# A change to a kernel

A Trainium2 kernel in Tile. Each change is traced through the code before it is run; then its result is given, and at the end why.

## The inputs

From the reference program:

~~~python
D_MODEL = 1024
BATCH = 1
SEQ = 512
DEPTH = 2
N_META = 16
Q_BLOCK = 128
GROUP_HEAD_DIM = 64
D_MIX = D_MODEL
ATTN_HEADS = 8
ATTN_HEAD_DIM = 64
D_ATTN = ATTN_HEADS * ATTN_HEAD_DIM
D_CONV = D_MIX // 4
D_SC = D_MIX - D_ATTN - D_CONV
CONV_KERNEL = 31
SC_KERNEL = 3
D_FF = 2816
FFN_KERNEL = 3
RMS_EPS = 1e-6
LN_EPS = 1e-5
IN_SPLITS = (D_ATTN, D_ATTN, D_ATTN, ATTN_HEADS,
             D_CONV, D_CONV,
             D_SC, D_SC, D_SC)
D_IN = sum(IN_SPLITS)
NEG_INF = -1e30
kernel_name = "hymba_style_fox_conformer_shortconv_hybrid"
_drawn_inputs = setup_inputs
def setup_inputs(seed: int = 0) -> dict:
    key = jax.random.key(seed)
    ks = jax.random.split(key, 20)
    f32 = jnp.float32
    def nrm(k, shape, scale):
        return jax.random.normal(k, shape, f32) * scale
    def gain(k, shape):
        return 1.0 + 0.05 * jax.random.normal(k, shape, f32)
    x = jax.random.normal(ks[0], (BATCH, SEQ, D_MODEL), f32)
    meta_tokens = nrm(ks[1], (N_META, D_MODEL), 1.0)
    col_scale = np.ones((D_IN,), np.float32)
    f0 = 3 * D_ATTN
    col_scale[f0:f0 + ATTN_HEADS] = 0.1
    w_in = nrm(ks[2], (DEPTH, D_MODEL, D_IN), D_MODEL ** -0.5) * jnp.asarray(col_scale)
    b_forget = jax.random.uniform(ks[3], (DEPTH, ATTN_HEADS), f32, 3.0, 6.0)
    return {
        "x": x,
        "meta_tokens": meta_tokens,
        "mix_pre_g": gain(ks[4], (DEPTH, D_MODEL)),
        "mix_post_g": gain(ks[5], (DEPTH, D_MODEL)),
        "w_in": w_in,
        "b_forget": b_forget,
        "a_dw_w": nrm(ks[6], (DEPTH, CONV_KERNEL, D_CONV), CONV_KERNEL ** -0.5),
        "a_dw_b": nrm(ks[7], (DEPTH, D_CONV), 0.02),
        "a_ln_g": gain(ks[8], (DEPTH, D_CONV)),
        "a_ln_b": nrm(ks[9], (DEPTH, D_CONV), 0.02),
        "a_pw_w": nrm(ks[10], (DEPTH, D_CONV, D_CONV), D_CONV ** -0.5),
        "sc_conv_w": nrm(ks[11], (DEPTH, SC_KERNEL, D_SC), SC_KERNEL ** -0.5),
        "head_g": gain(ks[12], (DEPTH, D_MIX)),
        "w_out": nrm(ks[13], (DEPTH, D_MIX, D_MODEL), D_MIX ** -0.5),
        "ffn_pre_g": gain(ks[14], (DEPTH, D_MODEL)),
        "ffn_post_g": gain(ks[15], (DEPTH, D_MODEL)),
        "ffn_w_up": nrm(ks[16], (DEPTH, D_MODEL, 2 * D_FF), D_MODEL ** -0.5),
        "ffn_conv_w": nrm(ks[17], (DEPTH, FFN_KERNEL, 2 * D_FF), FFN_KERNEL ** -0.5),
        "ffn_w_down": nrm(ks[18], (DEPTH, D_FF, D_MODEL), D_FF ** -0.5),
    }
def setup_inputs(seed=0):
    import zlib
    import numpy as np
    out = dict(_drawn_inputs(seed))
    spreads = {}
    factors = {'a_ln_b': 4.381}
    for name, (base, spread) in spreads.items():
        noise = np.random.default_rng([zlib.crc32(name.encode()), seed]).standard_normal(out[name].shape)
        drawn = base * np.exp(spread * noise) if base else spread * noise
        out[name] = __import__('jax').numpy.asarray(drawn.astype(out[name].dtype))
    for name, factor in factors.items():
        out[name] = (out[name] * factor).astype(out[name].dtype)
    return out
~~~

## The kernel

This version passes the check below. Parts that the changes do not touch are left out, as marked.

~~~python
from collections import deque
from contextlib import ExitStack
import concourse.bass as bass
import concourse.tile as tile
from concourse import mybir
from concourse._compat import with_exitstack
from concourse.masks import make_identity, make_upper_triangular
F32 = mybir.dt.float32
F32R = mybir.dt.float32r
BF16 = mybir.dt.bfloat16
AF = mybir.ActivationFunctionType
ALU = mybir.AluOpType
P = 128
D = 1024
KD = D // P
L = 528
N_META = 16
H = L // 2
DEPTH = 2
# ... lines 20 to 29 left out
SPLIT = {"w_out": 4, "ffn_w_down": 6}
FIRST = {"w_out": 4, "ffn_w_down": 6}
# ... lines 32 to 54 left out
def chunk_list():
    out = []
    for l in range(DEPTH):
# ... lines 58 to 62 left out
        for kind, j in mixer_steps():
# ... lines 64 to 73 left out
            elif kind == "pw":
                out.append(("a_pw_w", l, 0, 2, [(0, 256)]))
        for m in range(KD):
            out.append(("w_out", l, 0, KD, [(P * m, P)]))
# ... lines 78 to 84 left out
            f0 += n
    return out
def chunk_cols(c):
    return sum(n for _, n in c[4])
def wide_ids(chunks):
    out = set(range(1, FIRST["ffn_w_down"]))
# ... lines 91 to 97 stand in the diff
    return out
SC_COL = {"sc_c": C_SC, "sc_x": C_SX, "sc_b": C_SB}
def mixer_steps():
    return [("sc_c", 0), ("sc_x", 0), ("v", 0), ("q", 0), ("k", 0), ("sc_b", 0), ("q", 1), ("k", 1), ("q", 2),
            ("k", 2), ("v", 1), ("q", 3), ("k", 3), ("sc_c", 1), ("pw", 0), ("sc_x", 1), ("sc_b", 1)]
class Tok:
    def __init__(self, time=None):
        self.time = time
class Slot:
    def __init__(self):
        self.users, self.open, self.buf = [], True, None
    def use(self, *toks):
        self.users += toks
    def close(self, *toks):
        self.users += toks
        self.open = False
    @property
    def time(self):
        if self.open or any(u.time is None for u in self.users):
            return None
        return max((u.time for u in self.users), default=0.0)
class Ring:
    def __init__(self, bufs, taken=()):
        bufs = range(bufs) if isinstance(bufs, int) else bufs
        self.slots = deque(Slot() for _ in range(len(bufs) - len(taken)))
        for i, t in zip(bufs, self.slots):
            t.buf = i
            t.close()
        self.slots.extend(taken)
    def take(self, slot):
        slot.buf = self.slots.popleft().buf
        self.slots.append(slot)
class When:
    def __init__(self, get):
        self.get = get
    @property
    def time(self):
        toks = self.get()
        return None if toks is None else Flow.ready(toks)
class Soonest:
# ... lines 138 to 140 left out
    def time(self):
        return min((t for w in self.waits if (t := w.time) is not None), default=None)
class Head:
# ... lines 144 to 146 left out
    def time(self):
        return self.ring.slots[0].time
class Flow:
# ... lines 150 to 159 left out
    def op(self, eng, us, fn, after=(), prio=1, lat=0.0, takes=()):
        tok = Tok()
        self.n += 1
        waits = list(after) + [Head(r) for r, _ in takes]
# ... lines 164 to 166 left out
    def mm(self, us):
        self.pe += us
        return Tok(self.pe + 0.17)
    def thread(self, gen, first=False):
        self.threads.insert(0 if first else len(self.threads), [gen, [Tok(self.pe)]])
    def grab(self, ring, slot=None, *more):
        while True:
            for r in (ring, *more):
                t = r.slots[0].time
                if t is not None and t <= self.pe:
                    slot = slot or Slot()
# ... lines 178 to 181 left out
    def ready(waits, least=0.0):
        out = least
        for w in waits:
            t = w.time
            if t is None:
# ... lines 187 to 189 left out
    def settled(self):
        return all(t[0] in self.lasting for t in self.threads) and all(o[0] >= 2 for ops in self.pend.values() for o in ops)
    def run(self, stop=None):
        while True:
            if stop is not None and stop():
                return
            best = None
            for eng, ops in self.pend.items():
                can = [(r + self.HOP, o) for o in ops if (r := self.ready(o[4], o[7])) is not None]
                if can:
                    start = max(self.free[eng], min(r for r, _ in can))
                    o = min((o[0], r, o[1], o) for r, o in can if r <= start)[3]
                    if o[0] >= self.yields:
                        soon = [(r, q[0], q[1], q) for r, q in can if q[0] < o[0] - 0.5 and r < start + 0.6 * o[2]]
                        if soon:
                            start, _, _, o = min(soon)
                    if best is None or start < best[0]:
                        best = (start, eng, o)
            can = [(r, i) for i, t in enumerate(self.threads) if (r := self.ready(t[1])) is not None]
            if can:
                start = max(self.pe, min(r for r, _ in can))
                if best is None or start < best[0]:
                    best = (start, None, self.threads[min(i for r, i in can if r <= start)])
            if best is None:
                assert not self.threads and not any(self.pend.values()), "nothing can go on"
                return
            start, eng, o = best
            self.now = start
            if eng is not None:
                self.pend[eng].remove(o)
                _, _, us, fn, _, tok, lat, _, takes = o
                for r, slot in takes:
                    r.take(slot)
                fn()
                self.free[eng] = start + us
                tok.time = start + us + lat
                continue
            self.pe = max(self.pe, start)
            try:
                y = next(o[0])
            except StopIteration:
                self.threads.remove(o)
                continue
            o[1] = [Tok(0.0)] if y is None else [Tok(self.pe + y)] if isinstance(y, float) else y
# ... lines 234 to 246 left out
def tile_hybrid_trunk(ctx: ExitStack, tc: tile.TileContext, xT, wflat, pv_d, out):
# ... lines 248 to 250 left out
    def T(pool, shape, dt, tag, bufs=None):
        uid[0] += 1
        kw = {} if bufs is None else {"bufs": bufs}
        return pool.tile(list(shape), dt, tag=tag, name=f"{tag}_{uid[0]}", **kw)
    const = ctx.enter_context(tc.tile_pool(name="const", bufs=1))
    keep = ctx.enter_context(tc.tile_pool(name="keep", bufs=1))
    wp = ctx.enter_context(tc.tile_pool(name="wp", bufs=3))
    PE, ACT = mybir.EngineType.PE, mybir.EngineType.Activation
    DVE, POOL = mybir.EngineType.DVE, mybir.EngineType.Pool
# ... lines 260 to 267 stand in the diff
            i = PAIRS[n_pairs[0] % 2]
            n_pairs[0] += 1
        return psum[:, i:i + 2]
    pvs = []
    for l in range(DEPTH):
        pv = T(const, [P, NPV], F32, f"pv{l}")
        (nc.gpsimd if l else nc.sync).dma_start(pv, pv_d[l])
        pg = T(const, [P, NGAIN], F32, f"pg{l}")
        nc.vector.tensor_scalar_mul(pg, pv[:, :NGAIN], -0.5)
        pvs.append((pv, pg))
    ident_r = T(const, [P, P], F32R, "ident_r")
# ... lines 279 to 306 left out
    flow = Flow()
# ... lines 308 to 318 left out
    dram = ctx.enter_context(tc.tile_pool(name="dram", bufs=1, space=bass.MemoryType.DRAM))
    h_dram = T(dram, [P, KD, L], F32, "h_dram")
    g_dram = [T(dram, [2, HEADS, L], F32, f"g_dram{l}") for l in range(DEPTH)]
    chunks = chunk_list()
    offs = []
    o = 0
    for c in chunks:
# ... lines 326 to 329 left out
    wide = wide_ids(chunks)
    wx = [None]
    pw_place = [None]
    def wtile(i, tag):
        if chunks[i][0] == "a_pw_w":
            if tag == "whi":
                pw_place[0] = pw_place[0]()
            n = chunks[i][3] * chunk_cols(chunks[i])
            return pw_place[0][:, :n] if tag == "whi" else pw_place[0][:, n:2 * n]
        return T(wx[0], [P, WCHUNK], F32R, tag) if i in wide else T(wp, [P, CHUNK], F32R, tag)
    def prep_one():
        i = wpos[0]
        if i >= len(chunks):
            return
        wpos[0] += 1
        kn, n = chunks[i][3], chunk_cols(chunks[i])
# ... lines 346 to 352 left out
    ahead = [i for i, c in enumerate(chunks) if c[1] == DEPTH - 1 and c[0] == "w_in"]
# ... lines 354 to 356 left out
    for i in ahead:
        sz = chunks[i][3] * chunk_cols(chunks[i])
        due.extend([(i, 0, sz)] if sz <= WCHUNK else [(i, 0, sz // 2), (i, sz // 2, sz)])
    def split_ahead():
# ... lines 361 to 363 left out
        sz = chunks[i][3] * chunk_cols(chunks[i])
# ... lines 365 to 371 left out
    def prefetch(n):
        while wpos[0] < len(chunks):
# ... lines 374 to 382 left out
    def act(us, fn, *after, **kw):
        return flow.op("act", us, fn, after, **kw)
    def dve(us, fn, *after, **kw):
        return flow.op("dve", us, fn, after, **kw)
    def gp(us, fn, *after, **kw):
        return flow.op("pool", us, fn, after, **kw)
    def dma(out, in_, *after, **kw):
        return flow.op("sp", 0.35, lambda: nc.sync.dma_start(out, in_), after, **kw)
    class Early:
# ... lines 392 to 426 stand in the diff
    raws = Ring(3)
    split = {"rot": Ring(3), "wide": Ring(WIDE), "pw": [Ring(1) for _ in range(DEPTH)]}
    coming = deque()
    fetched, filled = [], []
    def plan_begins():
        flow.now = flow.pe = max([flow.now, flow.pe] + list(flow.free.values()))
        p_rings()
        while ready:
            i, w = ready.popleft()
            coming.append((i, Block(w)))
        for kind, n in (("rot", 3), ("wide", WIDE)):
            split[kind] = Ring(n, [b.slot for i, b in coming if (i in wide) == (kind == "wide")])
    def plan_ends():
        flow.run()
        while coming:
            i, b = coming.popleft()
            ready.append((i, b.w))
    def plan_w(limit, prio=2):
        for i in range(wpos[0], min(limit, len(chunks))):
            plan_block(i, prio)
        wpos[0] = max(wpos[0], min(limit, len(chunks)))
    behind = []
    def plan_block(i, prio):
        kn, n = chunks[i][3], chunk_cols(chunks[i])
# ... lines 451 to 453 left out
        slot = Slot()
        queue = "wdma" if i >= FIRST["ffn_w_down"] else "sp"
        def bring(to, src):
# ... lines 457 to 459 left out
            flow.free["pool"] = max(flow.free.get("pool", 0.0), flow.now) + GP_DMA
# ... lines 461 to 471 left out
        ring = split["pw"][chunks[i][1]] if chunks[i][0] == "a_pw_w" else split["wide" if i in wide else "rot"]
        if i in home:
            def fetch():
                ws = wtile(i, "whi"), wtile(i, "wlo")
                for t, d in zip(ws, (home[i][0], home[i][1])):
                    bring(t[:, :sz].bitcast(F32), d[:, :sz])
                b.w = tuple(t[:, :sz].rearrange("p (k n) -> p k n", n=n) for t in ws)
            b.tok = flow.op(queue, 2 * dma_us(sz), fetch, filled, prio=prio, lat=dma_lat(sz), takes=[(ring, b.slot)])
            fetched[:] = [b.tok]
            coming.append((i, b))
# ... lines 482 to 487 left out
        b.tok = dve(dve_us(sz), low, a, prio=prio)
        slot.close(b.tok)
        coming.append((i, b))
    def blocks_w(n):
        return [coming.popleft()[1] for _ in range(n)]
    def flow_w():
        b = blocks_w(1)[0]
        yield [b.tok]
        return b
    def mm3(dst, w, ks, rhs, start=True, stop=True, cols=slice(None)):
        n = len(ks)
        for i, k in enumerate(ks):
            for p, (a, b) in enumerate(((0, 0), (0, 1), (1, 0))):
                for hf, d in dst.items():
                    nc.tensor.matmul(d, lhsT=w[a][:, k, cols],
                                     rhs=rhs(b, k, hf),
                                     start=start and i == 0 and p == 0,
                                     stop=stop and i == n - 1 and p == 2)
# ... lines 506 to 510 left out
    class First:
        def __init__(self, rhs, n, at):
            self.rhs, self.n, self.at = rhs, n, at
            self.ws, self.ps, self.tok = [], {}, {}
            self.slot = {(hf, i): Slot() for hf in range(2) for i in range(max(FIRST.values()))}
        def alone(self, hf, both, *ids):
            slots = [(yield from flow.grab(pring[0]["mm" if both else "s"], self.slot[hf, ids[0]]))]
# ... lines 518 to 526 left out
        def steps(self, hf, *group):
            items = [i for b in group for i in b[1:]]
            yield [self.ws[i].tok for i in items]
            for both, *ids in group:
                if both is None:
                    for i in ids:
                        slot = yield from flow.grab(pring[0]["n"], self.slot[hf, i])
                        self.ps[hf, i] = psum[:, slot.buf, :self.n[hf]]
                    continue
                slot = yield from flow.grab(pring[0]["mm" if both else "s"], self.slot[hf, ids[0]])
                t = mmt(slot.buf) if both else psum[:, slot.buf]
                for j, i in enumerate(ids):
                    self.ps[hf, i] = t[:, j, :self.n[hf]] if both else t[:, :self.n[hf]]
            for k in range(KD):
                yield [When(lambda: self.at.get((hf, k - k % 2)))]
                for i in items:
                    mm3({hf: self.ps[hf, i]}, self.ws[i].w, [k], self.rhs, start=k == 0, stop=k == KD - 1)
                    tok = flow.mm(3 * mm_us(self.n[hf]))
                    if k == KD - 1:
                        self.tok[hf, i] = tok
                        if hf:
                            self.ws[i].slot.close(tok)
                yield
# ... lines 550 to 592 left out
        def factor(self, key, n, out=None):
# ... lines 594 to 633 left out
    def pre_norm(norms, key, hg, hg_at, a, z, at, hf, prio):
# ... lines 635 to 637 left out
        def pair(k, prio):
# ... lines 639 to 647 left out
    def post_norm(norms, key, nkey, h, h_at, a, z, yp, g, g_next, at, hf, prio, out_at, y_out, on_pe=()):
# ... lines 649 to 652 left out
        for k in on_pe:
            if k:
                slots = []
# ... lines 656 to 658 left out
            else:
                slots = [(yield from flow.grab(pring[0]["mm"]))]
# ... lines 661 to 665 left out
        def pair(k, prio):
# ... lines 667 to 694 left out
        for k in on_pe:
            yield [scaled[k // 2]]
            t, slots = sums[k]
# ... lines 698 to 715 left out
        def gated(self, hf, j, tok, rz=None, rz_at=None):
# ... lines 717 to 733 left out
    def mixer(l, ypool, first, close_first, spans, front, rz0_at):
# ... lines 735 to 740 left out
        if not begun_front:
            front = Front(ms.enter_context(tc.tile_pool(name=f"mq{l}", bufs=1, reuse_waits="tile")), first)
        mq = front.pool
        mp = ms.enter_context(tc.tile_pool(name=f"mp{l}", bufs=1, reuse_waits="tile"))
        y, y_at = {}, {}
        early = Early(spans, y, y_at)
# ... lines 747 to 763 left out
        def renorm(k):
            c = half_sl(0)
            hi, lo = uhi[:, k:k + 2, c], ulo[:, k:k + 2, c]
            box, slot = {}, Slot()
            def whole():
                box["t"] = two(T(mp, [P, L], F32, "yta", 2))
# ... lines 770 to 772 left out
            d = dve(dve_us(2 * H), lambda: nc.vector.tensor_mul(
                box["t"], box["t"], rz0.unsqueeze(1).to_broadcast([P, 2, H])), d, rz0_at[0], prio=1)
# ... lines 775 to 778 left out
        un, renormed = Ring(2), []
        def firsts():
            for j in range(2):
                if j:
                    yield [gated_at[0, j]]
                yield from first.steps(1, (True if j else None, 2 * j, 2 * j + 1))
# ... lines 785 to 787 left out
            yield from first.steps(1, (True, 4, 5))
        if not begun_front:
            for j in range(2):
                gated(0, j, first.tok[0, 2 * j + 1], rz0, rz0_at[0])
            for k in range(0, KD, 2):
                renorm(k)
        flow.thread(firsts())
        flow.run(lambda: not flow.threads)
        sc, sc_at = {}, {}
        def sc_c(j):
            t = sc[j] = T(mq, [P, L], F32, "sccx")
            def use(hf, ps, tok, rz=None):
                c = half_sl(hf)
                if rz is not None:
# ... lines 802 to 829 left out
        def sc_b(j):
            t = sc[j]
            def use(hf, ps, tok):
# ... lines 833 to 835 left out
                if hf:
                    flow.thread(sc_norm(j), True)
                return [d]
            return use
        evacs = []
        for i, make in ((4, sc_c), (5, sc_x)):
            use = make(0)
            for hf in range(2):
# ... lines 844 to 851 stand in the diff
            return psum[:, slot.buf], slot
        def proj(use):
            blk = yield from flow_w()
            w = blk.w
            for hf in range(2):
                d, slot = yield from bank("mm")
                d = d[:, :H]
                for k in range(KD):
                    mm3({hf: d}, w, [k], u_rhs, start=k == 0, stop=k == KD - 1)
                    tok = flow.mm(3 * mm_us(H))
# ... lines 862 to 867 left out
        def ytiles(i):
            return (T(ypool, [P, L], F32R, f"yhi{i}"), T(ypool, [P, L], F32R, f"ylo{i}"))
        def rsq(x, slot, eps, tok, prio=1):
            mine = Slot()
            box = {}
            us = act_us(H)
            def ln():
                box["r"], box["t"] = (T(mp, [P, H], F32, f"rs_{i}", 2) for i in "rt")
# ... lines 876 to 885 left out
        def head_norm(i, yt, hf, x, slot, eps, tok):
# ... lines 887 to 896 left out
            y_at[i, hf] = [g, d]
            return d
        def plain_head_norm(i, yt, sq, toks, waits=()):
# ... lines 900 to 902 left out
            for hf in range(2):
                yield [sqs[hf]]
                ps, slot = yield from bank("acc","mm")
                nc.tensor.matmul(ps[:, :H], lhsT=bd, rhs=sq[:, half_sl(hf)], start=True, stop=True)
                out.append(head_norm(i, yt, hf, ps[:, :H], slot, RMS_EPS, flow.mm(4 * mm_us(H))))
# ... lines 908 to 910 left out
            sq = T(mq, [P, L + 2], F32, "cxp")[:, :L]
            yield from plain_head_norm(6 + j, sc[j], sq, [sc_at[j, "b", hf] for hf in range(2)])
            sc_done[j] = True
        sc_done = {}
        fx = T(ap, [P, 5, HEADS], F32, "fx")
# ... lines 916 to 922 stand in the diff
        nc.gpsimd.affine_select(out=causal[:, 400 - P:], in_=causal[:, 400 - P:], compare_op=ALU.is_ge, fill=NEG, base=0,
                                pattern=[[-1, P]], channel_multiplier=1)
        kh = [[T(ap, [P, L], F32R, f"k{i}{p}") for p in range(2)] for i in range(4)]
        qh = [[T(ap, [P, L], F32R, f"q{i}{p}") for p in range(2)] for i in range(4)]
        def rows(hd):
# ... lines 928 to 937 left out
        g_hl = [T(mp, [P, L], F32, "sq", 2)[:HEADS].bitcast(F32R) for _ in range(2)]
# ... lines 939 to 942 left out
        def v_proj(j):
# ... lines 944 to 959 left out
            for b in range(5):
                n = min(P, L - P * b)
                ps, slot = yield from bank("mm")
                for k in range(KD):
# ... lines 964 to 969 left out
                    tok = flow.mm(3 * mm_us(nw))
# ... lines 971 to 978 left out
            if nw > 256:
                flow.thread(forget_gate(fs), True)
        def forget_gate(toks):
# ... lines 982 to 993 left out
            ps, slot = yield from bank("s1")
# ... lines 995 to 997 left out
            g = dve(0.25, lambda ps=ps: nc.vector.tensor_copy(gt.rearrange(flat), ps[:, :5 * HEADS]), flow.mm(0.9), prio=0)
# ... lines 999 to 1001 left out
            for b0, b1 in ((0, 3), (3, 5)):
                ps, slot = yield from bank("s1")
# ... lines 1004 to 1084 left out
        def maxima():
            for hd in range(HEADS):
                yield [When(lambda: k_at.get(hd)), When(lambda: q_at[hd] if hd // 2 in k2_at else None),
                       When(lambda: gate_at.get(hd))] + ([When(lambda: begun.get(hd - 1))] if hd else [])
                q1, k1 = qh[hd % 4][0], kh[hd % 4][0]
                mcol = T(mp, [P, 6], F32R, "mcol", 2)
                col_at = []
                for b, (qs, n) in enumerate(QB):
                    end = qs + n
                    pieces = [(0, end)] if end <= 512 else [(0, H), (H, end)]
                    for i, (a, z) in enumerate(pieces):
                        s, slot = yield from bank("s1")
                        s = s[:n, :z - a]
                        nc.tensor.matmul(s, lhsT=q1[:, qs:end], rhs=k1[:, a:z], start=True, stop=True)
                        tok = flow.mm(mm_us(z - a, n))
                        last = z == end
                        def reduce(s=s, n=n, a=a, z=z, last=last, i=i, b=b):
                            junk = T(mp, [P, 400], BF16, "junk")
                            c0 = 400 - P + n - (z - a) if last else 0
                            nc.vector.tensor_tensor_reduce(
                                junk[:n, :z - a], in0=s, in1=causal[:n, c0:c0 + z - a], scale=1.0,
                                scalar=-3e38 if i == 0 else mcol[:n, 5:6].bitcast(F32), op0=ALU.add, op1=ALU.max,
                                accum_out=mcol[:n, b:b + 1] if last else mcol[:n, 5:6])
                        d = dve(dve_us(z - a) + 0.08, reduce, tok, prio=0)
                        slot.close(d)
                        yield
                    col_at.append(d)
                mrow = rows(hd)[2]
                at = []
                for group in (QB[:4], QB[4:]):
                    yield [col_at[QB.index(g)] for g in group]
                    ps, slot = yield from bank("s1")
                    c0, c1 = group[0][0], group[-1][0] + group[-1][1]
                    for qs, n in group:
                        b = QB.index((qs, n))
                        nc.tensor.matmul(ps[:1, qs - c0:qs - c0 + n], lhsT=mcol[:n, b:b + 1],
                                         rhs=ident_r[:n, :n], start=True, stop=True)
                    tok = flow.mm(0.07 * len(group))
                    at.append(act(act_us(c1 - c0), lambda ps=ps, c0=c0, c1=c1: nc.scalar.activation(
                        q1[mrow, c0:c1], ps[:1, :c1 - c0], AF.Copy, scale=-1.0), tok, prio=0))
                    slot.close(at[-1])
                    yield
                max_at[hd] = at
        begun = {}
        p_slot, p_box, p_at = {}, {}, {}
        def logits(hd, b, s0, s1):
# ... lines 1131 to 1134 left out
            st, slot = yield from bank("st")
# ... lines 1136 to 1169 left out
        def weighing():
            flat = slice(N_META, L)
            for pr in range(HEADS // 2):
                pair = (2 * pr, 2 * pr + 1)
# ... lines 1174 to 1190 left out
                one = lambda hd: root
# ... lines 1192 to 1203 left out
                waits = norm_at.get(pr - 2, [zero])
# ... lines 1205 to 1220 left out
        def exponentials():
            for hd in range(HEADS):
                yield [When(lambda: max_at.get(hd)), When(lambda: q2_at.get(hd))]
                for b in range(5):
                    spans = [(0, N_META), (N_META, L)] if b == 0 else [(P * b, L)]
                    for s0, s1 in spans:
                        tok = yield from logits(hd, b, s0, s1)
                        begun[hd] = [tok]
                        if b == 4:
                            st_at[hd] = [tok]
                        yield
        def att_norms():
            for pr in range(HEADS // 2):
                yield [When(lambda: acc_at.get(pr))]
                yt, sq = att[pr]
                toks, out = [], []
                for hf in range(2):
                    ps, slot = yield from bank("s1")
                    nc.tensor.matmul(ps[:, :H], lhsT=bd, rhs=sq[:, half_sl(hf)], start=True, stop=True)
                    toks.append(flow.mm(4 * mm_us(H)))
                    out.append(head_norm(pr, yt, hf, ps[:, :H], slot, 0.0, toks[-1]))
                    yield
                norm_at[pr] = out + toks
        def conv_tail(blk):
# ... lines 1245 to 1250 left out
            for hf in range(2):
                c = half_sl(hf)
                ps, slot = yield from bank("acc","mm")
                for j in range(2):
                    nc.tensor.matmul(ps[:, :H], lhsT=om_c, rhs=conv[j][:, c], start=j == 0, stop=j == 1)
                tok = flow.mm(8 * mm_us(H))
# ... lines 1257 to 1276 left out
            for hf in range(2):
                c = half_sl(hf)
                yield [at[hf, 0], at[hf, 1]]
                ps, slot = yield from bank("acc","mm")
                for j in range(2):
                    nc.tensor.matmul(ps[:, :H], lhsT=om_c, rhs=sq[j][:, c], start=j == 0, stop=j == 1)
                box, mine, e = rsq(ps[:, :H], slot, LN_EPS, flow.mm(8 * mm_us(H)))
# ... lines 1284 to 1288 left out
            for m in range(2):
                yield ends
                yt = T(mq, [P, L], F32, "cacc", 2)
                for hf in range(2):
                    ps, slot = yield from bank("acc","mm")
                    mm3({hf: ps[:, :H]}, w, range(2), lambda b, k, hf: a2[k][b][:, half_sl(hf)],
                        cols=slice(P * m, P * (m + 1)))
                    tok = flow.mm(6 * mm_us(H))
# ... lines 1297 to 1301 left out
            for m in range(2):
                sq = T(mq, [P, L + CK - 1], F32, "apad", 2)[:, :L]
                flow.thread(plain_head_norm(4 + m, yts[m], sq, [got[m, hf] for hf in range(2)]), True)
        def fill():
            for kind, j in mixer_steps()[2:]:
                if kind == "v":
                    yield from v_proj(j)
                elif kind == "q":
                    yield from q_proj(j)
                elif kind == "k":
                    yield from k_proj(j)
                elif kind == "pw":
                    blk = yield from flow_w()
                    flow.thread(conv_tail(blk), True)
                else:
                    if j == 1 and kind == "sc_c":
                        yield [When(lambda: [zero] if 0 in sc_done else None)]
                    yield from proj({"sc_c": sc_c, "sc_x": sc_x, "sc_b": sc_b}[kind](j))
        over = set()
# ... lines 1321 to 1341 stand in the diff
        out_at = {}
        def evac(m, hf, src, tok, slot):
            a, z = spans[hf]
            d = yp[:, m:m + 2, a:z]
            if merge:
                e = dve(dve_us(2 * n[hf]), lambda: nc.vector.tensor_add(d, d, src), tok, prio=0)
                slot.close(e)
                a = norms.square(("y", hf), m, d, n[hf], e, prio=0)
                y_out[hf, m] = [act(act_us(n[hf]) + 0.06, lambda i=i: nc.scalar.activation(
                    d[:, i, :], d[:, i, :], AF.Copy, scale=gpost[:, m + i:m + i + 1]), a, prio=0.6 * hf) for i in range(2)] if GA else []
                return
            es = [act(act_us(n[hf]) + 0.06, lambda i=i: nc.scalar.activation(
                d[:, i, :], src[:, i, :], AF.Copy, scale=gpost[:, m + i:m + i + 1]), tok, prio=0) for i in range(2)]
            slot.close(norms.square(("y", hf), m, src, n[hf], tok, prio=0), *es)
            y_out[hf, m] = es
        y_out = {}
        rz0_at = []
        alone = merge and first is None
        if alone:
            norms.alone["y", 1] = 1
        def evac_alone(m, i, src, tok):
            hf = 1
            a, z = spans[hf]
            d = yp[:, m + i, a:z]
            e = dve(dve_us(n[hf]), lambda: nc.vector.tensor_add(d, d, src), tok, prio=0)
            b = norms.square_alone(("y", hf), 1 + i, d, n[hf], e, prio=0)
            y_out.setdefault((hf, m), []).append(act(act_us(n[hf]) + 0.06, lambda: nc.scalar.activation(
                d, d, AF.Copy, scale=gpost[:, m + i:m + i + 1]), b, prio=0.6))
            return e
        def products():
# ... lines 1372 to 1380 stand in the diff
                            continue
                        slots = []
                        for _ in range(2):
                            slots.append((yield from flow.grab(pring[0]["mm"])))
                        t = [mmt(x.buf) for x in slots]
                        for group in (ks[:-1], ks[-1:]):
                            for h in range(2):
                                for i in range(2):
                                    yield [ws[i].tok]
                                    for k in group:
                                        yield y_at(k)
                                        mm3({h: t[h][:, i, :n[h]]}, ws[i].w, [k], rhs, start=k == ks[0], stop=k == ks[-1])
                                        tok = flow.mm(3 * mm_us(n[h]))
                                        yield
                                if k == ks[-1]:
                                    evac(0, h, t[h][:, :, :n[h]], tok, slots[h])
                        for b in ws[:2]:
                            b.slot.close(tok)
                        continue
                    for m in range(m0, z, 2):
                        slot = yield from flow.grab(pring[0]["mm"])
                        t = mmt(slot.buf)
                        es = []
                        for i in range(2):
                            b = ws[m + i]
                            yield [b.tok]
                            for k in ks:
                                yield y_at(k)
                                mm3({hf: t[:, i, :n[hf]]}, b.w, [k], rhs, start=k == ks[0], stop=k == ks[-1])
                                tok = flow.mm(3 * mm_us(n[hf]))
# ... lines 1411 to 1417 left out
                        else:
                            evac(m, hf, t[:, :, :n[hf]], tok, slot)
        def ends(hf):
            a, z = spans[hf]
            raw = first is not None and not (merge and hf)
            yield from post_norm(norms, ("y", hf), None if first is None else ("h", hf), h, [] if merge else list(h_at.values()), a, z, yp,
                                 gpost if merge and not GA else None, gpre if raw else None, first and first.at, hf, hf, out_at, y_out, (0, 2) if alone and hf else ())
            if first is None:
                for k in range(0, KD, 2):
                    dma(out[:, k:k + 2, a - N_META:z - N_META], h[:, k:k + 2, a:z], out_at[hf, k])
            elif merge:
                for k in range(0, KD, 4):
                    dma(h_dram[:, k:k + 4, a:z], h[:, k:k + 4, a:z], out_at[hf, k], out_at[hf, k + 2])
                if raw:
                    yield from norms.factor(("h", hf), n[hf], out=rz0)
                    rz0_at.append(norms.sums["h", hf]["r_at"])
                    return
                hg_at = {(hf, k): gained(h, yp, a, z, k, gpre, out_at[hf, k], hf + 0.05 + 0.01 * k) for k in range(0, KD, 2)}
                yield from pre_norm(norms, ("h", hf), yp, hg_at, a, z, first.at, hf, hf)
            else:
                yield from norms.factor(("h", hf), n[hf], out=rz[:, a:z])
                scaled(hf, norms.sums["h", hf]["r_at"])
        for hf in range(2):
            flow.thread(ends(hf))
        flow.thread(products())
        if first is not None:
            flow.thread(first_half(first, not merge))
        flow.run(flow.settled)
        return rz0_at
    def first_half(first, ffn):
        if ffn:
            yield from first.steps(0, (False, 0), (False, 1), (True, 2, 3))
            yield from first.steps(1, (True, 2, 3))
            yield from first.steps(1, (False, 0), (False, 1))
# ... lines 1452 to 1460 stand in the diff
    wxs = wide_pool("wx0")
    after_mixer = [next(i for i, c in enumerate(chunks) if c[0] == "w_out" and c[1] == l and i in wide) for l in range(DEPTH)]
    after_first = [next(i for i, c in enumerate(chunks) if c[0] == "ffn_w_up" and c[1] == l) + FIRST["w_out"] + 3
                   for l in range(DEPTH)]
    after_down = next(i for i, c in enumerate(chunks) if c[1] == 1) + FIRST["ffn_w_down"]
    every = {PE, ACT, DVE, POOL}
    ypool = ctx.enter_context(tc.tile_pool(name="yg", bufs=1))
    ms = ExitStack()
    u_raw = [[T(ypool, [P, L], F32R, f"y{n}{k}")[:, :H] for k in range(KD)] for n in ("hi", "lo")]
    first = First(lambda b, k, hf: u_rhs(b, k, hf) if hf else u_raw[b][k], [H, H], {})
    front = Front(ms.enter_context(tc.tile_pool(name="mq0", bufs=1, reuse_waits="tile")), first)
    with tc.tile_pool(name="pre", bufs=2, reuse_waits="tile") as sp, tc.manual_schedule(engines=every):
# ... lines 1473 to 1475 left out
        for i in range(WARM):
            nc.tensor.matmul(psum[:, 7, :H], lhsT=warm[:, :P], rhs=warm, start=True, stop=True)
        flow.pe += WARM_US
        plan_w(1, -1)
        h, h_at = load_h(sp, xT)
        plan_w(FIRST["ffn_w_down"], 0.2)
        plan_w(after_mixer[0])
# ... lines 1483 to 1493 left out
        for hf in range(2):
# ... lines 1495 to 1497 left out
        def normed(hf, prio):
            c = half_sl(hf)
            key = ("h", hf)
            yield from norms.factor(key, H, out=None if hf else rz0)
            s = norms.sums[key]
# ... lines 1503 to 1517 left out
        rz_at = When(lambda: [norms.sums["h", 0]["r_at"]] if "r_at" in norms.sums["h", 0] else None)
        def opening():
            for j in range(2):
                yield from first.alone(0, True, 2 * j, 2 * j + 1)
                front.gated(0, j, first.tok[0, 2 * j + 1], rz0, rz_at)
            for i in (4, 5):
                yield from first.alone(0, False, i)
        first.ws = blocks_w(FIRST["ffn_w_down"])
        flow.thread(normed(0, 1.2))
        flow.thread(normed(1, 0.7))
        flow.thread(opening())
        flow.run(flow.settled)
        rz0_at = [norms.sums["h", 0]["r_at"]]
    for l in range(DEPTH):
# ... lines 1532 to 1535 left out
        o_spans = [(t0, t0 + fw), (t0 + fw, L)]
        i0 = max(t0 - 2, 0)
        i_spans = [(i0, H), (H, L)]
        iws = [z - a for a, z in i_spans]
        off = i0 - t0 + 2
        def gains(name, pg=pg):
# ... lines 1542 to 1550 stand in the diff
                a, z = i_spans[hf]
                return (uhi, ulo)[b][:, k, a:z]
            rz = T(fp, [P, L], F32, "rz", 1)
            zs = [T(fp, [P, 2 + L], F32, f"z{i}", 1) for i in range(4)]
            if off:
                for t in zs:
                    nc.gpsimd.memset(t[:, :off], 0.0)
            def scaled(i, srcs):
# ... lines 1559 to 1562 left out
                for (a, z), src in zip(i_spans, srcs):
                    nc.vector.tensor_mul(t[:, off + a - i0:off + z - i0], src, rz[:, a:z])
            def scaled_half(hf, r_at):
                a, z = i_spans[hf]
                for i, t in enumerate(zs):
                    d = dve(dve_us(z - a), lambda i=i, t=t: nc.vector.tensor_mul(
                        t[:, off + a - i0:off + z - i0], first.ps[hf, i], rz[:, a:z]), r_at,
                        When(lambda i=i: [first.tok[hf, i]] if (hf, i) in first.tok else None), prio=hf)
# ... lines 1571 to 1575 left out
            with tc.manual_schedule(engines=every):
                flow.yields = YF
                h, h_at = load_h(fp, xT if l == 0 else h_dram)
                plan_w(after_first[l], WP)
                late = {k: max(t.time for hf in range(2) for t in y_at[k, hf]) for k in range(KD)}
                finish(norms, h, h_at, i_spans, sorted(range(KD), key=late.get),
                       lambda b, k, hf: y[k][b][:, i_spans[hf][0]:i_spans[hf][1]],
                       lambda k: y_at[k, 0] + y_at[k, 1], yp,
                       gains("mix_post_g"), gains("ffn_pre_g"), SPLIT["w_out"], first, rz, scaled_half, early)
# ... lines 1585 to 1593 left out
            def ffn_gate(f):
# ... lines 1595 to 1605 left out
                ghi = T(ypool, [P, L], F32R, f"yhi{slot}")[:, :2 * fw]
                glo = T(ypool, [P, L], F32R, f"ylo{slot}")[:, :2 * fw]
# ... lines 1608 to 1612 left out
            for part, nf in enumerate(PARTS):
                for f in range(f0, f0 + nf):
                    for i in (2 * f, 2 * f + 1):
                        if i < len(zs):
                            continue
                        if i < FIRST["w_out"]:
# ... lines 1619 to 1621 left out
                        ps = mmt()
                        mm3({hf: ps[:, hf, :iws[hf]] for hf in range(2)}, w, range(KD), u_in)
                        scaled(i, [ps[:, :, :H]] if i0 == 0 else [ps[:, hf, :iws[hf]] for hf in range(2)])
                    g[f] = ffn_gate(f)
                ks = list(range(nf))
                grhs = lambda b, k, hf, f0=f0: g[f0 + k][b][:, fw * hf:fw * (hf + 1)]
                if part < len(PARTS) - 1:
                    for m in range(KD):
                        w = next_w()
                        ps = mmt()
                        if final:
                            mm3({0: ps[:, 0, :2 * fw]}, w, ks, lambda b, k, hf, f0=f0: g[f0 + k][b][:, :2 * fw])
                            d, src = yp[:, m, t0:], ps[:, 0, :2 * fw]
                        else:
                            mm3({hf: ps[:, hf, :fw] for hf in range(2)}, w, ks, grhs)
# ... lines 1637 to 1641 left out
                else:
                    gpre = None if final else pvs[l + 1][1][:, _COLS["mix_pre_g"]:]
                    first = None if final else First(u_rhs, [H, H], {})
                    with tc.manual_schedule(engines=every):
# ... lines 1646 to 1652 left out
                        rz0_at = finish(norms, h, {}, o_spans, ks, grhs, lambda k, nf=nf: t_last if k == nf - 1 else [], yp,
# ... lines 1654 to 1695 left out
~~~

## The check

Each version is built for the chip and then run in the instruction-level simulator with its race detector on. The run must end, and the outputs must be finite and agree with the reference within bounds. A version can fail by a data race, a semaphore race, a deadlock, NaN or inf, wrong values, a read of memory that it has not written, or a refusal by the build. The simulator fills memory that was never written with NaN and refuses most reads of bytes that still belong to an earlier tile. Tile gives a tile its slot at its first write; tiles of one tag take their slots in the order in which the code first writes them, while other ready work may be reordered; a deadlock over slots is found when the kernel is built.

## Change 1, to the kernel above

~~~diff
--- before.py
+++ after.py
@@ -91,7 +91,7 @@
     for i, c in enumerate(chunks):
         if c[0] == "w_out" or (c[0] == "ffn_w_down" and c[2] + c[3] == NF):
             m = c[4][0][0] // P
-            if m > KD - SPLIT[c[0]]:
+            if m > KD - SPLIT[c[0]] + (c[0] == "w_out") or c[0] == "w_out" and m in (2, 3):
                 out.add(i)
             if m == KD - 1:
                 out.update(range(i + 2, i + 1 + FIRST[c[0]]))
@@ -260,8 +260,8 @@
     psum = T(ctx.enter_context(tc.tile_pool(name="psum", bufs=1, space=PSUM)), [P, 8, 512], F32, "psum")
     pring = [None]
     PAIRS = (0, 5)
-    def p_rings(pairs=()):
-        pring[0] = {"mm": Ring(PAIRS, pairs), "s": Ring((2, 3)), "n": Ring((4, 7))}
+    def p_rings(pairs=(), singles=()):
+        pring[0] = {"mm": Ring(PAIRS, pairs), "s": Ring((2, 3), singles), "n": Ring((4, 7))}
     n_pairs = [0]
     def mmt(i=None):
         if i is None:
@@ -392,35 +392,38 @@
         def __init__(self, spans, y, y_at):
             self.spans, self.y, self.y_at = spans, y, y_at
             self.ws, self.t, self.tok = [], {}, {}
-            self.slot = {hf: Slot() for hf in range(2)}
-        def begin(self, hf, i, *after):
-            if not self.ws:
-                self.ws = blocks_w(2)
-            self.slot[hf].buf = i
-            flow.thread(self.steps(hf, i, after))
+            self.slot = {key: Slot() for key in ((0, 0), (0, 1), (2, 0))}
+        def begin(self, m0, hf, i, *after):
+            while len(self.ws) < m0 + 2:
+                for i, b in [x for x in coming if chunks[x[0]][0] == "w_out"][:2]:
+                    coming.remove((i, b))
+                    self.ws.append(b)
+            self.slot[m0, hf].buf = i
+            flow.thread(self.steps(m0, hf, i, after))
             flow.lasting.append(flow.threads[-1][0])
-        def steps(self, hf, i, after):
+        def steps(self, m0, hf, i, after):
+            key, ws = (m0, hf), self.ws[m0:m0 + 2]
             a, z = self.spans[hf]
             halves = (hf,) if a >= H * hf and z <= H * (hf + 1) else (0, 1)
             there = {k: When(lambda k=k: [t for h in halves for t in self.y_at[k, h]]
                              if all((k, h) in self.y_at for h in halves) else None) for k in range(KD)}
-            yield list(after) + [b.tok for b in self.ws]
-            self.t[hf] = mmt(i)
+            yield list(after) + [b.tok for b in ws]
+            self.t[key] = mmt(i)
             n = 0
             while there:
                 yield [Soonest(list(there.values()))]
                 k = min((t, k) for k, w in there.items() if (t := w.time) is not None)[1]
                 del there[k]
                 for m in range(2):
-                    mm3({hf: self.t[hf][:, m, :z - a]}, self.ws[m].w, [k], lambda b, k, hf: self.y[k][b][:, a:z],
+                    mm3({hf: self.t[key][:, m, :z - a]}, ws[m].w, [k], lambda b, k, hf: self.y[k][b][:, a:z],
                         start=n == 0, stop=n == KD - 1)
                     tok = flow.mm(3 * mm_us(z - a))
                     yield
                 n += 1
-            self.tok[hf] = [tok]
-            if len(self.tok) == 2:
-                for b in self.ws:
-                    b.slot.close(tok, *self.tok[1 - hf])
+            self.tok[key] = [tok]
+            if m0 == 0 and (0, 1 - hf) in self.tok:
+                for b in ws:
+                    b.slot.close(tok, *self.tok[0, 1 - hf])
     class Block:
         def __init__(self, w=None):
             self.w, self.tok, self.slot = w, Tok(0.0), Slot()
@@ -844,8 +847,9 @@
                 evacs += use(hf, first.ps[hf, i], first.tok[hf, 5], rz0 if hf == 0 else None)
         flow.run(lambda: all(t.time is not None for t in evacs + renormed + list(gated_at.values())))
         close_first()
-        ap = ms.enter_context(tc.tile_pool(name=f"ap{l}", bufs=1, side="right", reuse_waits="tile"))
-        banks = {"mm": Ring((0, 1)), "s1": Ring((3, 4)), "st": Ring((5, 6)), "acc": Ring((2, 7))}
+        aps = ExitStack()
+        ap = aps.enter_context(tc.tile_pool(name=f"ap{l}", bufs=1, side="right", reuse_waits="tile"))
+        banks = {"mm": Ring((0, 1)), "s1": Ring((4, 7)), "st": Ring((5, 6)), "acc": Ring((2, 3))}
         rings = {"p": Ring(NPT), "rs": Ring(2)}
         def bank(kind, *more):
             slot = yield from flow.grab(banks[kind], None, *(banks[k] for k in more))
@@ -916,7 +920,7 @@
         nc.gpsimd.memset(fx, 0.0)
         vals = T(ap, [P, 5, HEADS, DH], F32, "vals")
         nc.gpsimd.memset(vals[:, 4], 0.0)
-        pw_place[0] = lambda: T(ap, [P, 1024], F32R, "pw")
+        pw_place[0] = lambda: T(mp, [P, 1024], F32R, "pw")
         gt = T(ap, [P, 5, HEADS], F32, "gt")
         causal = T(ap, [P, 400], BF16, "causal")
         nc.gpsimd.memset(causal, 0.0)
@@ -1321,21 +1325,30 @@
         def then(name, gen):
             yield from gen
             over.add(name)
-            if over >= {"maxima", "fill"} and 0 not in early.t and name in ("maxima", "fill"):
+            if name == "exponentials":
+                early.begin(0, 1, PAIRS[1], *banks["st"].slots)
+            if over >= {"maxima", "fill"} and name in ("maxima", "fill"):
                 pair = list(banks["mm"].slots)
                 banks["mm"].slots = banks["s1"].slots
-                early.begin(0, PAIRS[0], *pair)
-            if over == {"maxima", "fill", "exponentials"}:
-                early.begin(1, PAIRS[1], *banks["st"].slots)
-        for g in (then("maxima", maxima()), weighing(), att_norms(), then("exponentials", exponentials()),
-                  then("fill", fill())):
-            flow.thread(g)
-        flow.run(lambda: len(over) == 3 and flow.settled())
-        return y, y_at, early
+                early.begin(0, 0, PAIRS[0], *pair)
+            if over >= attention and name in attention:
+                pair = list(banks["acc"].slots)
+                banks["acc"].slots = banks["s1"].slots
+                aps.close()
+                opened.append(wide_pool(f"wy{l}"))
+                plan_w(after_mixer[l] + 2)
+                early.begin(2, 0, 2, *pair)
+        opened = []
+        attention = {"maxima", "exponentials", "weighing", "att_norms"}
+        for name, gen in (("maxima", maxima()), ("weighing", weighing()), ("att_norms", att_norms()),
+                          ("exponentials", exponentials()), ("fill", fill())):
+            flow.thread(then(name, gen))
+        flow.run(lambda: len(over) == 5 and flow.settled())
+        return y, y_at, early, opened[0]
     def finish(norms, h, h_at, spans, ks, rhs, y_at, yp, gpost, gpre, nsplit, first=None, rz=None, scaled=None,
                early=None):
         merge = rz is None
-        ws = blocks_w(KD) if early is None else early.ws + blocks_w(KD - 2)
+        ws = blocks_w(KD) if early is None else early.ws + blocks_w(KD - len(early.ws))
         if first is not None:
             first.ws = blocks_w(FIRST["ffn_w_down" if merge else "w_out"])
         n = [z - a for a, z in spans]
@@ -1372,9 +1385,10 @@
             m1 = KD - nsplit
             for m0, z in [(m, m + 2) for m in range(0, m1, 2)] + [(m1, KD)]:
                 for hf in range(2):
-                    if m0 == 0 and early is not None:
-                        yield [When(lambda: early.tok.get(hf))]
-                        evac(0, hf, early.t[hf][:, :, :n[hf]], early.tok[hf][0], early.slot[hf])
+                    key = (m0, hf)
+                    if early is not None and key in early.slot:
+                        yield [When(lambda: early.tok.get(key))]
+                        evac(m0, hf, early.t[key][:, :, :n[hf]], early.tok[key][0], early.slot[key])
                         continue
                     if m0 == 0:
                         if hf:
@@ -1452,9 +1466,8 @@
         else:
             yield from first.steps(0, (True, 0, 1))
             yield from first.steps(0, (True, 2, 3), (False, 4), (False, 5))
-    def wide_pool(name, pairs=()):
+    def wide_pool(name):
         st = ExitStack()
-        p_rings(pairs)
         split["wide"] = Ring(WIDE)
         wx[0] = st.enter_context(tc.tile_pool(name=name, bufs=WIDE, side="right", reuse_waits="tile"))
         return st
@@ -1542,9 +1555,12 @@
             return pg[:, _COLS[name]:_COLS[name] + KD]
         with ms, tc.manual_schedule(engines=every):
             flow.yields = YM
-            y, y_at, early = mixer(l, ypool, first, wxs.close, i_spans, front, rz0_at)
+            y, y_at, early, wxs = mixer(l, ypool, first, wxs.close, i_spans, front, rz0_at)
         ms, front = ExitStack(), None
-        wxs = wide_pool(f"wy{l}", [early.slot[hf] for hf in range(2)])
+        also = Slot()
+        also.buf = 3
+        also.close(early.slot[2, 0])
+        p_rings([early.slot[0, hf] for hf in range(2)], [early.slot[2, 0], also])
         with tc.tile_pool(name=f"fp{l}", bufs=2, reuse_waits="tile") as fp:
             yp = T(fp, [P, KD, L], F32, "yp", 1)
             def u_in(b, k, hf):
~~~

### Trace

1. The diff, hunk by hunk.
 - `wide_ids`: for `w_out`, the `m` that go to the wide ring change from m > 4 to m > 5 or m in (2, 3). `ffn_w_down` keeps m > 2.
 - `p_rings`: gains `singles`, taken slots for the "s" ring (PSUM banks 2, 3).
 - `Early`: slots, tiles and tokens are keyed by (m0, hf), three keys in all. `begin` now pulls `w_out` blocks out of `coming` by itself.
 - `banks`: "s1" becomes (4, 7) and "acc" becomes (2, 3). "mm" (0, 1) and "st" (5, 6) stay. Pool `ap` moves to its own stack, `aps`.
 - `pw` moves from pool `ap` to pool `mp`, 4 KiB per partition.
 - `then` and thread start: three places call `begin`, five threads are named, and `wy{l}` is opened inside the mixer.
 - `finish`: the number of blocks still fetched, and the lookup by key in `products`.
 - `wide_pool` no longer sets the PSUM rings. The main loop calls `p_rings` with the early slots.

2. The weights. `chunk_list` appends `w_out` in order m = 0..7. In the new `wide_ids`, KD - SPLIT + 1 = 8 - 4 + 1 = 5, so m = 6, 7 and m = 2, 3 are wide and m = 0, 1, 4, 5 go through "rot". `after_mixer[l]` is the first wide `w_out`, now m = 2. `plan_w(after_mixer[0])` therefore plans up to and including m = 1, and `plan_w(after_mixer[l] + 2)` adds m = 2 and 3 after `wy{l}` is opened. The early matmuls want exactly these four blocks, so the planning is consistent.

3. The banks in the mixer. mm {0, 1}, acc {2, 3}, s1 {4, 7} and st {5, 6} are disjoint and cover all eight. The early tiles are meant to be 0..1, 5..6 and 2..3, each after the ring over them is finished. The "mm" and "acc" rings are redirected to "s1" before their banks are handed over, and the old slots go in as `*after`. As intended, this closes.

4. Does `begin` find its blocks? The text is:
 `def begin(self, m0, hf, i, *after):`
 `while len(self.ws) < m0 + 2:`
 `for i, b in [x for x in coming if chunks[x[0]][0] == "w_out"][:2]:`
 For m0 = 0 the first call sees an empty `ws`, filters `coming` to the `w_out` entries and takes two. `coming` holds pairs (chunk number, Block), as in `coming.append((i, b))`. Both m = 0 and m = 1 are there, so the loop ends after one pass. The list is a copy, so removing from `coming` inside the loop is safe. A second call with m0 = 0 finds len(ws) = 2 and skips the loop. For m0 = 2 it runs once more and takes m = 2, 3. No endless loop arises.

5. What is `i` after the loop? The parameter `i` is the PSUM bank at which the pair starts: `early.begin(0, 1, PAIRS[1], ...)` passes 5, `early.begin(0, 0, PAIRS[0], ...)` passes 0, and `early.begin(2, 0, 2, ...)` passes 2. The `for i, b` statement is an ordinary loop in the same function, so it binds the same name. The comprehension uses `x` and protects nothing. After the loop `i` is the chunk number of the second block taken. The next lines are:
 `self.slot[m0, hf].buf = i`
 `flow.thread(self.steps(m0, hf, i, after))`
 Both use the chunk number. The old code called `blocks_w(2)`, which has its own scope and did not touch `i`.

6. How large is that number? The first six chunks are fetched by `first.ws = blocks_w(FIRST["ffn_w_down"])`. Before `w_out`, `fill` walks `mixer_steps()[2:]`, 15 steps. Four of them go directly from `fill` to `proj`, which takes one block each by `flow_w`, and `pw` takes one. That alone gives 6 + 5 = 11 chunks. The bodies of `v_proj`, `q_proj` and `k_proj` that fetch weights are left out. With one block each the total is 21, and m = 1 has number 22. Without them the number is still at least 12.

7. Where it goes. `steps` runs `self.t[key] = mmt(i)`, and `mmt` with `i` not None ends in `return psum[:, i:i + 2]`. The tile is `[P, 8, 512]`. A start of about 22, and never below 12, lies outside the eight banks. The Trainium skill's PSUM page gives 8 banks of 2 KiB per partition, so there is no memory there at all. The matmul then writes `self.t[key][:, m, :z - a]` with m = 0 and 1.

8. Could this path be avoided? The first `begin` is either the one for "exponentials" or the one when "maxima" and "fill" are both over. Whichever comes first has an empty `ws`, so it enters the loop and loses its bank. The `begin(2, 0, 2, ...)` call has len(ws) = 2 < 4 or, if it came first, 0 < 4, so it always enters the loop. No ordering of the threads escapes, and both layers run the mixer. The slot's `buf` would also carry the bad number to `p_rings`, whose `self.slots.extend(taken)` hands it to the next `grab`, if the code got that far.

9. How would it show? The code of the tile's indexing is left out. A checked slice stops at `psum[:, 22:24]`. An unchecked one gives an address past the PSUM tile. In either case the event is an access outside the tile, and it precedes any value that reaches the output. Whether a stop while tracing counts as a builder refusal cannot be read from the text.

10. The remaining places, briefly. `aps.close()` runs only when all four attention threads are over, and `opened.append` runs once since each name arrives once. `flow.run(lambda: len(over) == 5 ...)` precedes `opened[0]`. `pw` now lives in `mp`, so its readers in `conv_tail` do not depend on `ap` closing.

11. The `key` closures. `When(lambda: early.tok.get(key))` is evaluated while the generator is suspended at that yield, so `key` still holds the current value. It closes.

12. `finish`: KD - len(early.ws) = 8 - 4 = 4 blocks remain, m = 4..7. `ws` is then m = 0..7 in order. (2, 1) is not in `early.slot`, so the ordinary path handles it, using `ws[2]` and `ws[3]`. Closing of these two slots would fall in the left-out lines 1411 to 1417.

13. Weighing. The certain fault is the rebinding of `i` in `begin`, met in the first layer's mixer on every schedule, with a bank index of at least 12 against 8. No other fault was found that comes earlier. The forecast is failure by an access out of bounds on the PSUM tile; the less likely label is a refusal by the build for the same slice.

Verdict before the run: it reads memory that it has not written, or goes out of bounds (chance of passing: 3 in 100).

### Result

The version was refused by the build.

~~~text
IndexError: slice (Some(24), Some(26), None) for dimension 1 is out of range [0, 8] for [128, 8, 512]
  line 1346, in mixer: flow.run(lambda: len(over) == 5 and flow.settled())
  line 229, in run: y = next(o[0])
  line 411, in steps: self.t[key] = mmt(i)
  line 270, in mmt: return psum[:, i:i + 2]
~~~

## Trying a fix

Step 5 of the trace already found this fault. The message's `Some(24), Some(26)` is `mmt(i)` slicing `psum[:, i:i + 2]`, with `i` the chunk number 24 left by `for i, b`, against 8 banks. One repair is to keep the parameter `i` unbound by the loop.

~~~diff
--- before.py
+++ after.py
@@ -396,7 +396,7 @@
         def begin(self, m0, hf, i, *after):
             while len(self.ws) < m0 + 2:
-                for i, b in [x for x in coming if chunks[x[0]][0] == "w_out"][:2]:
-                    coming.remove((i, b))
-                    self.ws.append(b)
+                for x in [x for x in coming if chunks[x[0]][0] == "w_out"][:2]:
+                    coming.remove(x)
+                    self.ws.append(x[1])
             self.slot[m0, hf].buf = i
             flow.thread(self.steps(m0, hf, i, after))
~~~

The parameter `i` now reaches `self.slot[m0, hf].buf` and `mmt(i)` as 5, 0 or 2, so every pair lies inside the eight banks. The patch adds no tile and no wait. What the first fault hid stays open: `aps.close()` while operations queued by `att_norms` may still read tiles of `ap`, the room for `wy{l}` beside `mp`, and the closing of `ws[2]` and `ws[3]` in left-out lines. A pass is somewhat more likely than not. Chance of passing: 62 in 100.

The patched version passed the check.

The run confirms that with `i` left alone the kernel builds and passes with the early tiles kept. It does not test the forecast's worries about `aps.close()`, the room for `wy{l}` and the closing of `ws[2]` and `ws[3]` one by one. The patch cures the fault and gives up no overlap and no part of the change. The printed code shows no other place to mend. The patched version was not run on a chip.

## Why change 1 failed

The rule is the range check on a tile's second dimension: a slice must stay within the size declared in `[P, 8, 512]`. Python gives a function one local scope, so a `for` statement in its body rebinds a parameter of the same name. Before the change, `blocks_w(2)` popped the blocks in a scope of its own, and `begin` kept its bank.

On a chip. The build refuses this version, so no program exists and nothing reaches a chip.

The trace in hindsight. The cause was found, but the label was wrong. Step 9 left open whether the stop counts as a refusal, and step 13 then ranked an access out of bounds first. `mmt(i)` is plain Python that runs while the kernel is being constructed, and slicing a tile of declared shape with a constant start is settled there, before any matmul on that slice is emitted. So step 7's "The matmul then writes" describes an instruction that was never issued. Step 9's "In either case the event is an access outside the tile" is false for the same reason: the checked slice stopped before any access was made.

Step 8 also allows `begin(2, 0, ...)` to come first with an empty `ws`. It cannot: `over >= attention` needs "exponentials", and that name's own `early.begin(0, 1, ...)` stands earlier in `then`.

Step 6's bound of 12 holds. Its estimate of 22 for m = 1 rests on one block for each unprinted projection. The message's number alone does not confirm or refute it, since the traceback does not say which `begin` started the thread. Step 13's finding of no earlier fault agrees with the pass of the patched version.

To carry over. When a change adds a loop inside a function that takes an index as a parameter, check that the loop variable does not rebind that parameter before its later uses. A constant tile slice beyond the declared shape is refused while the kernel is being built, so it belongs under a build refusal.
